# A change to a kernel

A Trainium2 kernel in raw Bass. Each change is traced through the code before it is run; then its result is given, and at the end why.

## The inputs

From the reference program:

~~~python
D_MODEL = 1024
BATCH = 1
SEQ = 512
DEPTH = 1
DEC_BATCH = 1
DEC_SEQ = 1024
PAST_LEN = 128
N_MEM = 256
GRID_W = 64
HEAD_DIM = 64
D_MIX = D_MODEL
D_SGU = D_MIX // 2
SGU_HEADS = D_SGU // HEAD_DIM
D_NA = D_MIX - D_SGU
NA_HEADS = D_NA // HEAD_DIM
D_IN = 2 * D_SGU + 3 * D_NA
CHUNK = 128
NA_KH_MAX = 8
NA_KW = 16
NA_QCOLS = 16
NA_KCOLS = 2 * NA_KW
N_COL_BLOCKS = GRID_W // NA_QCOLS
XA_HEADS = 4
XA_HEAD_DIM = 128
D_XA = XA_HEADS * XA_HEAD_DIM
N_GROUPS = 4
EXPERTS_PER_GROUP = 8
N_EXPERTS = N_GROUPS * EXPERTS_PER_GROUP
TOP_K_IN_GROUP = 2
D_EXPERT = 128
EPS = 1e-6
kernel_name = 'hymba_gmlp_natten_hmoe_encoder'
_drawn_inputs = setup_inputs
def setup_inputs(seed: int = 0) -> dict:
    key = jax.random.key(seed)
    ks = jax.random.split(key, 32)
    nrm = lambda k, shape, s: jax.random.normal(k, shape, jnp.float32) * s
    gain = lambda k, shape: 1.0 + 0.02 * jax.random.normal(k, shape, jnp.float32)
    L = DEPTH
    return {
        'x_prompt': nrm(ks[0], (BATCH, SEQ, D_MODEL), 1.0),
        'x_sample': nrm(ks[1], (DEC_BATCH, DEC_SEQ, D_MODEL), 1.0),
        'mem_prompt': nrm(ks[2], (BATCH, N_MEM, D_MODEL), 1.0),
        'mem_sample': nrm(ks[3], (DEC_BATCH, N_MEM, D_MODEL), 1.0),
        'g_mix': gain(ks[4], (L, D_MODEL)),
        'w_in': nrm(ks[5], (L, D_MODEL, D_IN), D_MODEL ** -0.5),
        'g_sgu_v': gain(ks[6], (L, D_SGU)),
        'sgu_w': nrm(ks[7], (L, SGU_HEADS, CHUNK, CHUNK), CHUNK ** -0.5),
        'sgu_b': 1.0 + nrm(ks[8], (L, SGU_HEADS, CHUNK), 0.02),
        'na_rpb': nrm(ks[9], (L, NA_HEADS, 2 * NA_KH_MAX - 1, 2 * NA_KW - 1), 0.1),
        'g_out_a': gain(ks[10], (L, D_SGU)),
        'g_out_b': gain(ks[11], (L, D_NA)),
        'w_out': nrm(ks[12], (L, D_MIX, D_MODEL), D_MIX ** -0.5),
        'g_xattn': gain(ks[13], (L, D_MODEL)),
        'g_mem': gain(ks[14], (L, D_MODEL)),
        'w_xq': nrm(ks[15], (L, D_MODEL, D_XA), D_MODEL ** -0.5),
        'w_xkv': nrm(ks[16], (L, D_MODEL, 2 * D_XA), D_MODEL ** -0.5),
        'w_xo': nrm(ks[17], (L, D_XA, D_MODEL), D_XA ** -0.5),
        'g_moe': gain(ks[18], (L, D_MODEL)),
        'w_router_group': nrm(ks[19], (L, D_MODEL, N_GROUPS), D_MODEL ** -0.5),
        'w_router_expert': nrm(ks[20], (L, D_MODEL, N_EXPERTS), D_MODEL ** -0.5),
        'w_exp_gate': nrm(ks[21], (L, N_EXPERTS, D_MODEL, D_EXPERT), D_MODEL ** -0.5),
        'w_exp_up': nrm(ks[22], (L, N_EXPERTS, D_MODEL, D_EXPERT), D_MODEL ** -0.5),
        'w_exp_down': nrm(ks[23], (L, N_EXPERTS, D_EXPERT, D_MODEL), D_EXPERT ** -0.5),
        'g_final': gain(ks[24], (D_MODEL,)),
    }
def setup_inputs(seed=0):
    import zlib
    import numpy as np
    out = dict(_drawn_inputs(seed))
    spreads = {}
    factors = {'g_sgu_v': 3.302,
     'sgu_b': 3.382,
     'g_out_a': 2.897,
     'g_out_b': 2.825,
     'g_xattn': 8.0,
     'g_mem': 5.429,
     'g_final': 8.114,
     'g_moe': 8.0}
    for name, (base, spread) in spreads.items():
        noise = np.random.default_rng([zlib.crc32(name.encode()), seed]).standard_normal(out[name].shape)
        drawn = base * np.exp(spread * noise) if base else spread * noise
        out[name] = __import__('jax').numpy.asarray(drawn.astype(out[name].dtype))
    for name, factor in factors.items():
        out[name] = (out[name] * factor).astype(out[name].dtype)
    return out
~~~

## The kernel

This version passes the check below. Parts that the changes do not touch are left out, as marked.

~~~python
import concourse.bass as bass
from concourse import mybir
from contextlib import ExitStack
F32 = mybir.dt.float32
F32R = mybir.dt.float32r
I32 = mybir.dt.int32
ALU = mybir.AluOpType
ACT = mybir.ActivationFunctionType
AX = mybir.AxisListType.X
P = 128
D = 1024
KT = D // P
SEQ_P, SEQ_S = 512, 1024
T = SEQ_P + SEQ_S
NT = T // P
CH = 512
NCH = T // CH
N_MEM = 256
HALF = 512
NH = 8
HD = 64
NPAIR = NH // 2
GW = 64
KC = 32
QC = 16
QROWS = 4
GTOK = QROWS * GW
NKG = T // GTOK
KREL = 12
XH = 4
NG, EPG = 4, 8
NE = NG * EPG
FE = 128
# ... lines 34 to 40 left out
NOVER = (2 * T + NE * (P - 1)) // P - NE
NOVER += 4 - NOVER % 4
NBLK = NE + NOVER
RING = 8
def hymba_encoder(nc, a, y_prompt, y_sample):
    ctx = ExitStack()
    with ctx:
# ... lines 48 to 52 left out
        def at(kb, *shape, dt=F32):
            used[0] += 1
            base = nc.sbuf_base + (-nc.sbuf_base) % 32
            return nc.alloc_sbuf_tensor_at(f"at_{kb}_{used[0]}".replace(".", "_"), [P, *shape], dt, offset=base + int(kb * 1024))[:]
        bank = [ctx.enter_context(nc.psum_tensor(f"bank{i}", [P, 512], F32)) for i in range(8)]
        def dram(name, shape, dt=F32):
            return nc.dram_tensor(name, shape, dt, kind="Internal").ap()
        y_mix = dram("y_mix", [T, 2 * HALF])
# ... lines 61 to 63 left out
        y_exp = dram("y_exp", [NBLK * P, D])
# ... lines 65 to 99 left out
        qk = at(144, NH, T)
        vals = at(0, NKG * 4, HALF)
        q_diag = [at(132 + 2 * j, 4, 2, QROWS, QC) for j in range(2)]
        na_o = [at(136 + j, 4, HD) for j in range(2)]
        na_p = [at(138 + 3 * j, 2, KREL * KC) for j in range(2)]
        na_pT = [at(194 + 3 * j, 2, KREL * KC) for j in range(2)]
        H = at(0, NT, D)
        w_out = [at(48 + 16 * n, KT, HALF) for n in range(2)]
        w_out_hi = [at(kb, KT, HALF, dt=F32R) for kb in (80, 128)]
        w_out_lo = [at(48 + 16 * n, KT, HALF, dt=F32R) for n in range(2)]
        y_cat = [at(96 + 4 * j, D) for j in range(2)]
        x_res = [at(104 + 4 * j, D) for j in range(2)]
        y_T = [at(112 + 4 * j, KT, P) for j in range(2)]
# ... lines 113 to 121 stand in the diff
        w_xq = at(80, KT, HALF)
        w_xo = at(144, XH, D)
        w_xo_hi = at(176, XH, D, dt=F32R)
        w_xo_lo = at(144, XH, D, dt=F32R)
        h_T = at(48, KT, CH)
        q_x = [at(160, XH, CH), at(96 + 24, XH, CH)]
        p_x = [at(72 + 2 * n, 2, N_MEM) for n in range(4)]
        pT_x = at(96, XH, 2, CH)
        o_hi, o_lo = at(64, XH, CH, dt=F32R), at(112, XH, CH, dt=F32R)
        r_T = [at(168 + 4 * j, KT, P) for j in range(2)]
        w_rt = at(202, KT, NG + NE)
        logit = at(203.25, NT, NG + NE)
# ... lines 134 to 137 left out
        zeros = at(206.5, 256)
# ... lines 139 to 153 left out
        before = at(184.25, P)
# ... lines 155 to 178 left out
        vals_here = [sem(f"vals_here_{n}") for n in range(NKG // 2)]
        v_stored, ya_stored = pair("v_stored"), pair("ya_stored")
        na_stored = pair("na_stored")
        const_made, ident_made, fill_made, bias_neg = (sem(n) for n in ("const_made", "ident_made", "fill_made", "bias_neg"))
# ... lines 183 to 190 left out
        hi_made, lo_made = sem("hi_made"), sem("lo_made")
        diag_zero, diag_ready, s_done, s_biased, s_min, p_exp, s_rcp = (
            sem(n) for n in ("diag_zero", "diag_ready", "s_done", "s_biased", "s_min", "p_exp", "s_rcp"))
        pt_done, pt_evac_s, pt_evac_v, o_done, o_evac = (
            sem(n) for n in ("pt_done", "pt_evac_s", "pt_evac_v", "o_done", "o_evac"))
        w_out_here, w_xkv_here, w_xq_here, w_xo_here, w_rt_here = (sem(n) for n in ("w_out_here", "w_xkv_here", "w_xq_here", "w_xo_here", "w_rt_here"))
        y_here, xr_here = pair("y_here"), pair("xr_here")
        yb_ready, yt_done = pair("yb_ready"), pair("yt_done")
        yT_evac, wo_done, h_added = sem("yT_evac"), sem("wo_done"), pair("h_added")
        mem_here = pair("mem_here")
        n_sq, n_eps, n_rs, n_ready, nt_done, nt_evac = (sem(n) for n in ("n_sq", "n_eps", "n_rs", "n_ready", "nt_done", "nt_evac"))
# ... lines 202 to 205 left out
        route, route_exp, exp_done, chosen, route_const, count_done, slot_ready = (
            sem(n) for n in ("route", "route_exp", "exp_done", "chosen", "route_const", "count_done", "slot_ready"))
# ... lines 208 to 213 left out
        y_sent, all_sent, unused_filled = pair("y_sent"), sem("all_sent"), sem("unused_filled")
        f_add, f_out = sem("f_add"), sem("f_out")
        yg_here, out_sent = pair("yg_here"), pair("out_sent")
        TPC = CH // P
        norms = [("mem", n) for n in range(4)] + [("h", t) for t in range(NT)] + [("moe", t) for t in range(NT)]
        groups = []
        stages = []
        def mm(*group):
            stages.append(("mm", len(groups)))
            groups.append(group)
        def T_of(*norm):
            stages.append(("T", norms.index(norm)))
        def interleave(*lists):
            longest = max(len(calls) for calls in lists)
            for n in range(longest):
                for calls in lists:
                    for m in range(n * len(calls) // longest, (n + 1) * len(calls) // longest):
                        calls[m][0](*calls[m][1:])
        def routing_of(tiles):
            calls = [(T_of, "moe", tiles[0])]
            for t, nxt in zip(tiles, tiles[1:]):
                calls += [(mm, "route", t), (T_of, "moe", nxt)]
            return calls + [(mm, "route", tiles[-1])]
        def S(n):
            stages.append(("S", n))
        def PT(n):
            stages.append(("PT", n))
        for n in range(4):
            T_of("mem", n)
        interleave([(mm, "k_mem", h) for h in range(XH)] + [(mm, "v_mem", n) for n in range(4)],
                   [(T_of, "h", n) for n in range(TPC)])
# ... lines 245 to 286 stand in the diff
            sq_at[n] = place["T", n - 2] + 1
        for n in range(1, len(norms)):
            pre_at[n] = place["T", n - 1]
        for n, (kind, t) in enumerate(norms):
            if kind == "moe":
                after = place["mm", groups.index(("xo", t, 1))] + 1
# ... lines 293 to 296 left out
        for k, st in enumerate(stages):
            order += [("sq", n) for n in range(len(norms)) if sq_at[n] == k]
# ... lines 299 to 324 left out
        NSTEP = 2 * NKG
        def na_steps():
            return [(2 * g + n, g, (2 * n, 2 * n + 1)) for g in range(NKG) for n in range(2)]
        def is_first(i, j):
            return isinstance(i, int) and i == 0 and j == 0
        W_UVV_PLACE = {1: 0, 0: 2, 2: 3}
        def split_x(t):
            return 1 if isinstance(t, int) and t == 0 else 3 + t
        def split_xT(n):
            return 3 + NT + (0 if n == 0 else n + 1)
        def split_w_qk(i, j):
            if is_first(i, j):
                return split_xT(0) + 1
            return 3 + NT + NCH + 2 * i + j
        def split_w_out(n):
            return 3 + NT + NCH + NH + n
        def split_y(t):
            return 3 + NT + NCH + NH + 2 + t
        SPLIT_W_XO = split_y(NT)
        def split_o(c, h):
            return SPLIT_W_XO + 1 + XH * c + h
        def make_hi(act, place, hi, x):
            nc.scalar.activation(hi, x, ACT.Copy).then_inc(hi_made, 1)
        def make_lo(dve, place, lo, x, hi):
            dve.wait_ge(hi_made, place + 1)
            nc.vector.tensor_tensor(lo, x, hi.bitcast(F32), ALU.subtract).then_inc(lo_made, 1)
        def split_products(out, terms):
            for k, (w_hi, w_lo, x_hi, x_lo) in enumerate(terms):
# ... lines 353 to 356 left out
        def first_then_loop(eng, n, body):
            body(0)
            with eng.Fori(1, n) as i:
                body(i)
        def tiles(eng, body, pairs=NT // 2):
# ... lines 362 to 377 left out
        def _(sp):
# ... lines 379 to 382 left out
            sp.dma_start(w_uvv[1], w_in[:, :, HALF:2 * HALF]).then_inc(w_in_here[1], 16)
# ... lines 384 to 391 left out
            sp.dma_start(w_uvv[0], w_in[:, :, 0:HALF]).then_inc(w_in_here[0], 16)
            sp.dma_start(w_uvv[2], w_in[:, :, 4 * HALF:5 * HALF]).then_inc(w_in_here[2], 16)
            rpb = a["na_rpb"][0]
            sp.wait_ge(fill_made, 1)
            sp.dma_start(pad_t[0:NH * 15, 39:55], rpb.rearrange("h r c -> (h r) c")[:, 7:23]).then_inc(pad_here, 16)
            sp.wait_ge(pad_here, 16)
            sp.dma_start(rpb_pad, pad_t[0:NH * 15, :]).then_inc(pad_here, 16)
            sp.wait_ge(pad_here, 32)
            sp.wait_ge(fill_made, 2)
            pad = rpb_pad.rearrange("(h r) c -> h r c", r=15)
            spread = 0
            for qc in range(QC):
                dst = bias_src[qc:P:QC]
# ... lines 405 to 415 left out
            def channel_tiles(i):
                for j in range(2):
                    sp.wait_ge(qk_done[j], i)
                    sp.dma_start(w_qk[j], w_in[:, :, bass.ds(2 * HALF + (2 * i + j) * P, P)]).then_inc(w_qk_here[j], 16)
            def spread_bias(h):
                for qr in range(QROWS):
                    p0 = (h % 2) * HD + qr * QC
                    src = bias_src[h * QC:(h + 1) * QC]
                    sp.dma_start(na_bias[p0:p0 + QC, h // 2], src[:, :, 3 - qr:15 - qr]).then_inc(bias_here, 16)
                    sp.dma_start(na_bias_row[p0:p0 + QC, h // 2, :, qr:qr + 8], src[:, :, 3:11]).then_inc(bias_here, 16)
            sp.wait_ge(att_done, NT)
            channel_tiles(0)
            sp.wait_ge(bias_neg, 2)
            for h in range(NH // 2):
                spread_bias(h)
            channel_tiles(1)
            for h in range(NH // 2, NH):
# ... lines 433 to 442 stand in the diff
            for g in range(NKG):
                rows = v_att[g * GTOK:(g + 1) * GTOK].rearrange("(r c) n -> r c n", c=GW)
                for n in range(4):
                    sp.dma_start(vals[:, 4 * g + n], rows[:, COL_START[n]:COL_START[n] + KC]).then_inc(vals_here[g // 2], 16)
# ... lines 447 to 477 stand in the diff
                for j in range(2):
# ... lines 479 to 487 stand in the diff
                one = slice(e, e + 1) if isinstance(e, int) else bass.ds(e, 1)
                sp.dma_start(w_gu[n][:, 0], a["w_exp_gate"][0, one].rearrange("e (k p) f -> p (e k) f", p=P)).then_inc(w_e_here[n], 16)
                sp.dma_start(w_gu[n][:, 1], a["w_exp_up"][0, one].rearrange("e (k p) f -> p (e k) f", p=P)).then_inc(w_e_here[n], 16)
# ... lines 491 to 496 stand in the diff
                sp.wait_ge(n_ready, n + 1)
                sp.dma_start(xn_moe[t * P:(t + 1) * P], hs[n % 2]).then_inc(xn_stored[n % 2], 16)
                if t == TPC - 1:
                    sp.wait_ge(mm_done, n_groups["q", NCH - 1, XH - 1] + 1)
                    for e in (0, 3):
# ... lines 502 to 505 left out
            with sp.Fori(0, NE // RING - 1) as r:
# ... lines 507 to 514 left out
            for t in range(NT):
# ... lines 516 to 519 left out
                for n in range(2):
                    sp.dma_start(y[2 * (t % 2) + n], out_st[t % 2][n * HD:(n + 1) * HD]).then_inc(out_sent[t % 2], 16)
# ... lines 522 to 525 left out
        def _(pool):
# ... lines 527 to 541 left out
            def load_x(rows, i, j):
                pool.wait_ge(xt_done[j], i)
                pool.dma_start(x_in[j], rows).then_inc(x_here[j], 16)
# ... lines 545 to 576 left out
            def head_pair(hp):
                for g in range(NKG):
                    pool.wait_ge(s_done, 2 * (NSTEP * hp + max(2 * g - 2, 0)))
                    for half in range(2):
                        rows = slice(half * HD, (half + 1) * HD)
                        q = qk[rows, hp, g * GTOK:(g + 1) * GTOK].rearrange("p (r n c) -> p n r c", n=4, c=QC)
                        pool.tensor_copy(q_diag[g % 2][rows, :, half], q).then_inc(diag_ready, 1)
# ... lines 584 to 632 left out
        def _(act):
# ... lines 634 to 659 left out
            def tile_work(i, j, last):
# ... lines 661 to 680 left out
                act.dma_start(v_att[bass.ds(t * P, P)], v_st[j]).then_inc(v_stored[j], 16)
# ... lines 682 to 689 left out
                for r in range(2):
                    dst = y_mix[bass.ds(i * GTOK, GTOK), 0:HALF].rearrange("(n r c) d -> n r c d", n=4, r=QROWS)
                    act.dma_start(dst[:, 2 * j + r], y_an[j][r * GW:(r + 1) * GW]).then_inc(ya_stored[j], 16)
# ... lines 693 to 697 left out
            for j in range(2):
                act.wait_ge(ya_stored[j], 16 * 2 * NT // 2)
# ... lines 700 to 710 left out
            def head_pair(hp):
                base = NSTEP * hp
                def exps(s):
                    width = len(NA_GROUPS[s // 2][0]) * P
                    act.wait_ge(s_min, base + s + 1)
                    for n in range(2):
                        p = na_p[s % 2][:, n, 0:width]
                        nc.scalar.activation(p, p, ACT.Exp, bias=na_st[:, 2 * (s % 2) + n:2 * (s % 2) + n + 1], scale=-1.0,
                                             accum_out=na_st[:, 4 + 2 * (s % 2) + n:5 + 2 * (s % 2) + n]).then_inc(p_exp, 1)
                def evac_pT(s):
                    width = len(NA_GROUPS[s // 2][0]) * P
                    act.wait_ge(pt_done, base + s + 1)
                    act.wait_ge(o_done, base + s - 1 if s >= 1 else base)
                    nc.scalar.activation(na_pT[s % 2][:, 0, 0:width], bank[4][:, 0:width], ACT.Copy).then_inc(pt_evac_s, 1)
                for s in range(NSTEP + 1):
                    if s < NSTEP:
# ... lines 727 to 737 stand in the diff
                nc.scalar.activation(yb_junk, y_cat[j][:, HALF:], ACT.Square, scale=HALF ** -0.5,
                                     accum_out=ms[:, j:j + 1]).then_inc(x_sq[j], 1)
            def split_y_tile(i, j):
                t = 2 * i + j
                act.wait_ge(yT_evac, 2 * (t + 1))
# ... lines 743 to 748 stand in the diff
            def out_tile(i, j, last, last_pair):
                if not last_pair:
                    square_y(i + 1, j)
                if not last:
                    split_y_tile(*((i, 1) if j == 0 else (i + 1, 0)))
# ... lines 754 to 764 stand in the diff
                    eng.wait_ge(mm_evac, n_groups["xo", t, 1] + 1)
            act.wait_ge(x_sq[1], NT)
            for what, n in order:
                if what == "sq":
                    wait_source(act, n)
                    if n >= 2:
                        act.wait_ge(nt_done, n - 1)
                    stored = (n - n_norms["moe", 0]) // 2
                    if stored > 0:
                        act.wait_ge(xn_stored[n % 2], 16 * stored)
                    nc.scalar.activation(hs[n % 2], source(n), ACT.Square, scale=D ** -0.5,
# ... lines 776 to 792 left out
                elif what == "PT":
                    c, t, hp = n // 8, (n % 8) // 2, n % 2
                    act.wait_ge(ptx_done, n + 1)
                    if n % 8 == 0 and c > 0:
                        act.wait_ge(mm_done, n_groups["o", c - 1, XH - 1] + 1)
# ... lines 798 to 803 left out
            def expert(b, half, n, r):
# ... lines 805 to 807 left out
                act.wait_ge(y_sent[n % 2], 16 * half)
                nc.scalar.activation(y_st[n % 2][:, 0:HALF], bank[5][:], ACT.Copy).then_inc(y_evac_s, 1)
                act.wait_ge(y_evac_s, b + 1)
                act.wait_ge(y_evac_v, b + 1)
                act.dma_start(y_exp[bass.ds(b * P, P)], y_st[n % 2]).then_inc(y_sent[n % 2], 16)
            expert_blocks(act, expert)
            act.wait_ge(table_ready, 1)
            act.wait_ge(unused_filled, 16 * NOVER)
            overflow_blocks(act, expert)
            used = act.value_load(over_n[0:1, 0:1], min_val=0, max_val=NOVER)
            act.wait_ge(y_sent[0], 16 * (NE // 2) + 16 * ((used + 1) // 2))
            act.wait_ge(y_sent[1], 16 * (NE // 2) + 16 * (used // 2))
# ... lines 820 to 828 left out
        def _(dve):
            nc.vector.memset(pad_t, MASKED).then_inc(fill_made, 1)
            nc.vector.memset(bias_src, MASKED).then_inc(fill_made, 1)
            nc.vector.memset(zeros, 0.0).then_inc(fill_made, 1)
# ... lines 833 to 861 left out
            def tile_work(i, j, last):
# ... lines 863 to 876 left out
                nc.vector.tensor_tensor(mixed.rearrange("p (h d) -> p h d", h=NH), bank[5][:].rearrange("p (h d) -> p h d", h=NH),
                                        sgu_b.unsqueeze(2).to_broadcast([P, NH, HD]), ALU.add).then_inc(mix_bias, 1)
# ... lines 879 to 883 left out
                dve.wait_ge(ya_stored[j], 32 * i)
# ... lines 885 to 889 left out
            for j in range(2):
                dve.wait_ge(ya_stored[j], 16 * 2 * NT // 2)
# ... lines 892 to 903 left out
            dve.wait_ge(bias_here, 16 * 3 * QC + 16 * 2 * NH * QROWS)
            def head_pair(hp):
                base = NSTEP * hp
                def scores(s):
                    keys, first, row_masked = NA_GROUPS[s // 2]
                    width = len(keys) * P
                    kind = s % 2
                    bias = (na_bias_row if row_masked else na_bias)[:, hp, kind:kind + 2, first:first + width // KC]
                    for n in range(2):
                        dve.wait_ge(s_done, 2 * (base + s) + n + 1)
                        if n == 0:
                            dve.wait_ge(pt_done, base + s - 1 if s >= 1 else base)
                        nc.vector.scalar_tensor_tensor(
                            na_p[s % 2][:, n, 0:width].rearrange("p (r c) -> p r c", c=KC),
                            bank[2 * (s % 2) + n][:, 0:width].rearrange("p (r c) -> p r c", c=KC), -NA_SCALE,
                            bias[:, n], ALU.mult, ALU.add).then_inc(s_biased, 1)
                    dve.wait_ge(s_biased, 2 * (base + s + 1))
                    nc.vector.tensor_reduce(na_st[:, 2 * (s % 2):2 * (s % 2) + 2], na_p[s % 2][:, :, 0:width], AX, ALU.min).then_inc(s_min, 1)
                def evac_pT(s):
                    width = len(NA_GROUPS[s // 2][0]) * P
                    dve.wait_ge(p_exp, 2 * (base + s + 1))
                    dve.wait_ge(o_evac, 2 * (base + s - 1) if s >= 1 else 2 * base)
                    nc.vector.reciprocal(na_st[:, 8 + 2 * (s % 2):10 + 2 * (s % 2)], na_st[:, 4 + 2 * (s % 2):6 + 2 * (s % 2)]).then_inc(s_rcp, 1)
                    dve.wait_ge(pt_done, base + s + 1)
                    dve.wait_ge(o_done, base + s - 1 if s >= 1 else base)
                    nc.vector.tensor_copy(na_pT[s % 2][:, 1, 0:width], bank[5][:, 0:width]).then_inc(pt_evac_v, 1)
                def evac_o(s):
                    g = s // 2
                    dve.wait_ge(o_done, base + s + 1)
                    dve.wait_ge(s_rcp, base + s + 1)
                    if s % 2 == 0:
                        dve.wait_ge(na_stored[g % 2], 32 * (3 * hp + g // 2))
                    for half in range(2):
                        rows = slice(half * HD, (half + 1) * HD)
                        o = bank[6 + s % 2][rows, 0:2 * P].rearrange("p (n d) -> p n d", n=2)[:, :, half * HD:(half + 1) * HD]
                        r = na_st[rows, 8 + 2 * (s % 2):10 + 2 * (s % 2)].unsqueeze(2).to_broadcast([HD, 2, HD])
                        nc.vector.tensor_tensor(na_o[g % 2][rows, 2 * (s % 2):2 * (s % 2) + 2], o, r, ALU.mult).then_inc(o_evac, 1)
                for s in range(NSTEP + 2):
                    if s < NSTEP:
                        scores(s)
                    if 1 <= s <= NSTEP:
# ... lines 945 to 954 stand in the diff
            def gain_evac(dst, n, gain, done):
                g = gain[:, 4 * n:4 * n + 4].unsqueeze(2).to_broadcast([P, 4, P])
                nc.vector.tensor_tensor(dst, bank[n][:].rearrange("p (k t) -> p k t", k=4), g, ALU.mult).then_inc(done, 1)
            def evac_yT(i, j):
                dve.wait_ge(yt_done[j], i + 1)
                if not is_first(i, j):
                    dve.wait_ge(wo_done, 2 * i + j - 1)
                for n in range(2):
                    gain_evac(y_T[j][:, 4 * n:4 * n + 4], n, g_out, yT_evac)
            def split_y_tile(i, j):
# ... lines 965 to 970 stand in the diff
            def add_rows(i, j, last, last_pair):
                if not last:
                    nxt = (i, 1) if j == 0 else (i + 1, 0)
                    evac_yT(*nxt)
                    split_y_tile(*nxt)
                if not last_pair:
                    scale_y(i + 1, j)
                t = 2 * i + j
                dve.wait_ge(wo_done, t + 1)
                dve.wait_ge(xr_here[j], 32 * (i + 1))
                for n in range(2):
                    cols = slice(n * HALF, (n + 1) * HALF)
                    nc.vector.tensor_tensor(H[:, t, cols], bank[2 + 2 * j + n][:], x_res[j][:, cols], ALU.add).then_inc(h_added[j], 1)
            out_tiles(dve, add_rows)
# ... lines 985 to 991 stand in the diff
                    dve.wait_ge(nt_done, n + 1)
                    if kind == "mem":
                        dst, gain = mem_T[:, :, t * P:(t + 1) * P], g_mem
                    elif kind == "h":
                        if t % TPC == 0 and t > 0:
                            dve.wait_ge(mm_done, n_groups["q", t // TPC - 1, XH - 1] + 1)
                        dst, gain = h_T[:, :, (t % TPC) * P:(t % TPC + 1) * P], g_xattn
                    else:
                        if t >= 2:
                            dve.wait_ge(mm_done, n_groups["route", t - 2] + 1)
                        dst, gain = r_T[t % 2], g_moe
                    for b in range(2):
                        gain_evac(dst[:, 4 * b:4 * b + 4], b, gain, nt_evac)
                elif what == "mm":
# ... lines 1006 to 1008 left out
                    if kind == "xo":
                        t, half = which
                        cols = slice(half * HALF, (half + 1) * HALF)
                        nc.vector.tensor_tensor(H[:, t, cols], H[:, t, cols], b[:], ALU.add).then_inc(mm_evac, 1)
# ... lines 1013 to 1016 left out
                    elif kind == "route":
                        nc.vector.tensor_copy(logit[:, which[0]], b[:, 0:NG + NE]).then_inc(mm_evac, 1)
                    else:
                        dst = {"k_mem": lambda: k_mem[:, which[0]], "v_mem": lambda: v_mem[:, which[0]],
                               "q": lambda: q_x[which[0] % 2][:, which[1]]}[kind]()
                        nc.vector.tensor_copy(dst, b[:]).then_inc(mm_evac, 1)
# ... lines 1023 to 1040 left out
            def step(ins):
                done[0] += 1
                ins.then_inc(route, 1)
                dve.wait_ge(route, done[0])
# ... lines 1045 to 1155 left out
        def _(pe):
# ... lines 1157 to 1178 left out
            def tile_work(i, j, last):
# ... lines 1180 to 1200 left out
                for h in range(NH):
                    mm = nc.tensor.matmul(bank[5][:, h * HD:(h + 1) * HD], sgu_wT[:, h], v_n[:, h * HD:(h + 1) * HD],
                                          start=True, stop=True)
                mm.then_inc(mix_done, 1)
# ... lines 1205 to 1207 left out
            def channel_tiles(i):
                for j in range(2):
                    pe.wait_ge(lo_made, split_w_qk(i, j) + 1)
                    pe.wait_ge(qk_evac_v[j], 2 * i)
                    pe.wait_ge(qk_evac_s[j], i)
                    for n in range(NCH):
                        c = slice(n * CH, (n + 1) * CH)
                        if is_first(i, j):
                            pe.wait_ge(lo_made, split_xT(n) + 1)
# ... lines 1217 to 1220 left out
            for j in range(2):
                pe.wait_ge(qk_evac_v[j], NH)
                pe.wait_ge(qk_evac_s[j], NH // 2)
            def head_pair(hp):
                base = NSTEP * hp
                def scores(s):
                    g = s // 2
                    keys = NA_GROUPS[g][0]
                    if s % 2 == 0:
                        pe.wait_ge(diag_ready, 2 * (NKG * hp + g + 1))
                    pe.wait_ge(s_biased, 2 * (base + s) - 2 if s >= 1 else 2 * base)
                    for n in range(2):
                        block = 2 * (s % 2) + n
                        q = q_diag[g % 2][:, block].rearrange("p h r c -> p (h r c)")
                        row0 = keys[0] * QROWS
                        k = qk[:, NPAIR + hp].rearrange("p (r c) -> p r c", c=GW)
                        k = k[:, row0:row0 + QROWS * len(keys), COL_START[block]:COL_START[block] + KC]
                        nc.tensor.matmul(bank[2 * (s % 2) + n][:, 0:P * len(keys)], q, k, start=True, stop=True).then_inc(s_done, 1)
                def transpose_p(s):
                    nk = len(NA_GROUPS[s // 2][0])
                    pe.wait_ge(p_exp, 2 * (base + s + 1))
                    pe.wait_ge(pt_evac_s, base + s)
                    pe.wait_ge(pt_evac_v, base + s)
                    for n in range(2):
                        for k in range(nk):
                            last = nc.tensor.transpose(bank[4 + n][:, k * P:(k + 1) * P], na_p[s % 2][:, n, k * P:(k + 1) * P], ident)
                    last.then_inc(pt_done, 1)
                def values(s):
                    keys = NA_GROUPS[s // 2][0]
                    pe.wait_ge(pt_evac_s, base + s + 1)
                    pe.wait_ge(pt_evac_v, base + s + 1)
                    pe.wait_ge(vals_here[keys[-1] // 2], 16 * 4 * 2)
                    pe.wait_ge(vals_here[keys[0] // 2], 16 * 4 * 2)
                    pe.wait_ge(o_evac, 2 * (base + s - 1) if s >= 1 else 2 * base)
                    for n in range(2):
                        for k, kg in enumerate(keys):
                            last = nc.tensor.matmul(bank[6 + s % 2][:, n * P:(n + 1) * P], na_pT[s % 2][:, n, k * P:(k + 1) * P],
                                                    vals[:, 4 * kg + 2 * (s % 2) + n, bass.ds(hp * P, P)],
                                                    start=(k == 0), stop=(k == len(keys) - 1))
                    last.then_inc(o_done, 1)
                for s in range(NSTEP + 2):
                    if s < NSTEP:
                        scores(s)
                    if 1 <= s <= NSTEP:
                        transpose_p(s - 1)
# ... lines 1266 to 1273 stand in the diff
                for k in range(KT):
                    last = nc.tensor.transpose(bank[k // 4][:, (k % 4) * P:(k % 4 + 1) * P], y_cat[j][:, k * P:(k + 1) * P], ident)
                last.then_inc(yt_done[j], 1)
            transpose_y(0, 0)
            def out_tile(i, j, last):
                if j == 0:
                    transpose_y(i, 1)
                elif not last:
                    transpose_y(i + 1, 0)
                t = 2 * i + j
                pe.wait_ge(lo_made, split_y(t) + 1)
                pe.wait_ge(h_added[j], 2 * i)
                for n in range(2):
                    mm = split_products(bank[2 + 2 * j + n][:], [(y_hi[j][:, k], y_lo[j][:, k], w_out_hi[n][:, k], w_out_lo[n][:, k])
                                                                 for k in range(KT)])
                mm.then_inc(wo_done, 1)
            tiles(pe, out_tile)
            for j in range(2):
                pe.wait_ge(h_added[j], NT)
            for what, n in stages:
                if what == "T":
                    pe.wait_ge(n_ready, n + 1)
                    pe.wait_ge(nt_evac, 2 * n)
                    for k in range(KT):
                        last = nc.tensor.transpose(bank[k // 4][:, (k % 4) * P:(k % 4 + 1) * P], hs[n % 2][:, k * P:(k + 1) * P], ident)
                    last.then_inc(nt_done, 1)
                elif what == "mm":
# ... lines 1301 to 1312 left out
                    elif kind == "q":
                        c, h = which
                        pe.wait_ge(w_xq_here, 16)
                        pe.wait_ge(nt_evac, 2 * (n_norms["h", TPC * c + TPC - 1] + 1))
# ... lines 1317 to 1322 left out
                    elif kind == "xo":
                        t, half = which
                        pe.wait_ge(lo_made, SPLIT_W_XO + 1)
                        pe.wait_ge(mm_evac, n_groups["o", t // TPC, XH - 1] + 1)
                        rows, cols = slice(t % TPC * P, (t % TPC + 1) * P), slice(half * HALF, (half + 1) * HALF)
                        split_products(b[:], [(o_hi[:, h, rows], o_lo[:, h, rows], w_xo_hi[:, h, cols], w_xo_lo[:, h, cols])
                                              for h in range(XH)]).then_inc(mm_done, 1)
                        continue
                    else:
                        t = which[0]
                        pe.wait_ge(w_rt_here, 32)
                        pe.wait_ge(nt_evac, 2 * (n_norms["moe", t] + 1))
                        b = b[:, 0:NG + NE]
                        steps = [(r_T[t % 2][:, k], w_rt[:, k]) for k in range(KT)]
                    for k, (w, x) in enumerate(steps):
                        mm = nc.tensor.matmul(b if kind == "route" else b[:], w, x, start=(k == 0), stop=(k == len(steps) - 1))
                    mm.then_inc(mm_done, 1)
                elif what == "S":
                    c, t, hp = n // 8, (n % 8) // 2, n % 2
                    seq = 0 if c * CH < SEQ_P else 1
                    pe.wait_ge(mm_evac, n_groups["q", c, XH - 1] + 1)
                    if n >= 2:
                        pe.wait_ge(px_exp, 2 * (n - 1))
                    for h in (2 * hp, 2 * hp + 1):
                        mm = nc.tensor.matmul(bank[6 + n % 2][:, (h % 2) * N_MEM:(h % 2 + 1) * N_MEM],
                                              q_x[c % 2][:, h, t * P:(t + 1) * P], k_mem[:, h, seq * N_MEM:(seq + 1) * N_MEM],
                                              start=True, stop=True)
                    mm.then_inc(sx_done, 1)
# ... lines 1351 to 1378 left out
            def expert(b, half, n, r):
                pe.wait_ge(xgt_evac, 2 * (b + 1))
                pe.wait_ge(w_e_here[n], 48 * (r + 1))
                for k in range(KT):
                    mm = nc.tensor.matmul(bank[2][:, 0:2 * FE], x_gT[n % 2][:, k], w_gu[n][:, :, k], start=(k == 0), stop=(k == KT - 1))
# ... lines 1384 to 1390 left out
                for k in range(2):
                    mm = nc.tensor.matmul(bank[5 + k][:], act_T[n % 2], w_dn[n][:, k * HALF:(k + 1) * HALF], start=True, stop=True)
# ... lines 1393 to 1414 left out
~~~

## The check

Each version is built for the chip and then run in the instruction-level simulator with its race detector on. The run must end, and the outputs must be finite and agree with the reference within bounds. A version can fail by a data race, a semaphore race, a deadlock, NaN or inf, wrong values, a read of memory that it has not written, or a refusal by the build. The simulator fills memory that was never written with NaN and refuses most reads of bytes that still belong to an earlier tile. The race detector takes semaphore waits and drains, with what follows from them, as order. Queue order serves between TensorE's matmuls and transposes, except in the row-tile case below; on another engine it does not order a compute instruction's write after an earlier compute instruction's read, whatever the distance. It also counts as data races, when nothing orders them, two engines on one PSUM bank and 32-partition quadrant, reads included; two matmuls from different row tiles of one tiling mode into one bank and quadrant; and two Pool instructions in which different Q7 cores both read or both write the same 16 partitions, the cores being counted from each operand's start partition. A wait on an engine's compute instruction covers its earlier compute instructions. Most reads of SBUF or PSUM bytes last written under another tensor's name are refused, padding included.

## Change 1, to the kernel above

~~~diff
--- before.py
+++ after.py
@@ -113,9 +113,9 @@
         y_hi = [at(176 + 4 * j, KT, P, dt=F32R) for j in range(2)]
         y_lo = [at(112 + 4 * j, KT, P, dt=F32R) for j in range(2)]
         yb_junk = at(198, HALF)
-        mem_in = [at(120 + 4 * j, D) for j in range(2)]
+        mem_in = [at(kb, D) for kb in (120, 124, 184, 188)]
         w_xkv = at(144, KT, D)
-        mem_T = at(176, KT, 4 * P)
+        mem_T = at(64, KT, 4 * P)
         k_mem = at(128, XH, 4 * P)
         v_mem = at(136, 4, HALF)
         hs = [at(194 + 4 * j, D) for j in range(2)]
@@ -245,42 +245,31 @@
         for h in range(XH):
             mm("q", 0, h)
         interleave([(S, n) for n in range(4)], [(T_of, "h", TPC + n) for n in range(TPC)])
+        def xo_of(c):
+            return [(mm, "xo", TPC * c + t, half) for t in range(TPC) for half in range(2)]
         for c in range(NCH):
-            if c > 0:
-                for n in range(4):
-                    S(8 * c + n)
-            softmax = []
+            softmax = [] if c == 0 else [(S, 8 * c + n) for n in range(4)]
             for n in range(8):
                 softmax.append((PT, 8 * c + n))
                 if n < 4:
                     softmax.append((S, 8 * c + 4 + n))
-            if c + 1 < NCH:
-                interleave(softmax, [(mm, "q", c + 1, h) for h in range(XH)])
+            if c == 0:
+                interleave(softmax, [(mm, "q", 1, h) for h in range(XH)])
+            elif c + 1 < NCH:
+                interleave(softmax, xo_of(c - 1), [(T_of, "h", TPC * (c + 1) + n) for n in range(TPC)]
+                           + [(mm, "q", c + 1, h) for h in range(XH)])
             else:
-                interleave(softmax, routing_of(range(TPC, 2 * TPC)))
+                interleave(softmax, xo_of(c - 1), routing_of(range(TPC)))
             for h in range(XH):
                 mm("o", c, h)
-            xo = [(mm, "xo", TPC * c + t, half) for t in range(TPC) for half in range(2)]
-            if c == 0:
-                interleave(xo, [(T_of, "h", 2 * TPC + n) for n in range(TPC)])
-            elif c + 1 < NCH:
-                interleave(xo, routing_of(range(TPC)))
-            else:
-                for call in xo[:3]:
-                    call[0](*call[1:])
-                last = 2 * TPC
-                T_of("moe", last)
-                for n, call in enumerate(xo[3:]):
-                    call[0](*call[1:])
-                    if n == 1:
-                        mm("route", last)
-                        T_of("moe", last + 1)
-                    elif n == 3:
-                        mm("route", last + 1)
-                        T_of("moe", last + 2)
-                mm("route", last + 2)
-                T_of("moe", last + 3)
-                mm("route", last + 3)
+        xo, last = xo_of(NCH - 1), 2 * TPC
+        interleave(xo, routing_of(range(TPC, 2 * TPC)) + [(T_of, "moe", last), (mm, "route", last)])
+        T_of("moe", last + 1)
+        mm("route", last + 1)
+        T_of("moe", last + 2)
+        mm("route", last + 2)
+        T_of("moe", last + 3)
+        mm("route", last + 3)
         place = {st: n for n, st in enumerate(stages)}
         sq_at, pre_at = {0: 0, 1: 0}, {0: 0}
         for n in range(2, len(norms)):
@@ -433,10 +422,6 @@
                 spread_bias(h)
             with sp.Fori(2, NH // 2) as i:
                 channel_tiles(i)
-            sp.wait_ge(fill_made, 3)
-            for b in range(NE, NBLK):
-                sp.dma_start(y_exp[b * P:(b + 1) * P].rearrange("p (a c) -> p a c", c=256),
-                             zeros.unsqueeze(1).to_broadcast([P, D // 256, 256])).then_inc(unused_filled, 16)
             for j in range(2):
                 sp.wait_ge(v_stored[j], 16 * NT // 2)
                 sp.wait_ge(qk_done[j], NH // 2)
@@ -447,31 +432,44 @@
             for n in range(2):
                 cols = a["w_out"][0][:, n * HALF:(n + 1) * HALF]
                 sp.dma_start(w_out[n], cols.rearrange("(k p) n -> p k n", p=P)).then_inc(w_out_here, 16)
+            def store_group(hp, g):
+                sp.wait_ge(o_evac, 4 * (NKG * hp + g + 1))
+                for half in range(2):
+                    dst = y_mix[g * GTOK:(g + 1) * GTOK, bass.ds(HALF + (2 * hp + half) * HD, HD)]
+                    sp.dma_start(dst.rearrange("(n q) d -> q n d", n=4),
+                                 na_o[g % 2][half * HD:(half + 1) * HD]).then_inc(na_stored[g % 2], 16)
             def head_pair(hp):
                 for g in range(NKG):
-                    sp.wait_ge(o_evac, 4 * (NKG * hp + g + 1))
-                    for half in range(2):
-                        dst = y_mix[g * GTOK:(g + 1) * GTOK, bass.ds(HALF + (2 * hp + half) * HD, HD)]
-                        sp.dma_start(dst.rearrange("(n q) d -> q n d", n=4),
-                                     na_o[g % 2][half * HD:(half + 1) * HD]).then_inc(na_stored[g % 2], 16)
-            first_then_loop(sp, NPAIR, head_pair)
-            for j in range(2):
-                sp.wait_ge(na_stored[j], 16 * 2 * NPAIR * NKG // 2)
-                sp.wait_ge(ya_stored[j], 16 * 2 * NT // 2)
+                    store_group(hp, g)
+            head_pair(0)
+            with sp.Fori(1, NPAIR - 1) as hp:
+                head_pair(hp)
+            for g in range(NKG - 1):
+                store_group(NPAIR - 1, g)
             def load_rows(i, j, x_rows):
-                sp.wait_ge(yt_done[j], i)
+                if not (isinstance(i, int) and i == 0):
+                    sp.wait_ge(yt_done[j], i)
                 sp.dma_start(y_cat[j], y_mix[bass.ds((2 * i + j) * P, P)]).then_inc(y_here[j], 16)
-                sp.wait_ge(h_added[j], 2 * i)
+                if not (isinstance(i, int) and i == 0):
+                    sp.wait_ge(h_added[j], 2 * i)
                 x_rows = x_rows.rearrange("(r n c) d -> n r c d", n=4, c=QC)
                 for n in range(2):
                     sp.dma_start(x_res[j][n * HD:(n + 1) * HD], x_rows[2 * j + n]).then_inc(xr_here[j], 16)
             for j in range(2):
+                sp.wait_ge(ya_stored[j], 16 * 2 * NT // 2)
+            sp.wait_ge(na_stored[0], 32 * (3 * (NPAIR - 1) + 1))
+            sp.wait_ge(s_biased, 2 * NPAIR * NSTEP)
+            for j in range(2):
                 load_rows(0, j, a["x_prompt"][0][0:GTOK])
+            store_group(NPAIR - 1, NKG - 1)
+            for j in range(2):
+                sp.wait_ge(na_stored[j], 16 * 2 * NPAIR * NKG // 2)
             sp.dma_start(w_xkv, a["w_xkv"][0].rearrange("(k p) n -> p k n", p=P)).then_inc(w_xkv_here, 16)
             sp.dma_start(w_rt[:, :, 0:NG], a["w_router_group"][0].rearrange("(k p) n -> p k n", p=P)).then_inc(w_rt_here, 16)
             sp.dma_start(w_rt[:, :, NG:], a["w_router_expert"][0].rearrange("(k p) n -> p k n", p=P)).then_inc(w_rt_here, 16)
-            for j in range(2):
-                sp.dma_start(mem_in[j], a["mem_prompt"][0][j * P:(j + 1) * P]).then_inc(mem_here[j], 16)
+            for n, rows in enumerate((a["mem_prompt"][0], a["mem_sample"][0])):
+                for j in range(2):
+                    sp.dma_start(mem_in[2 * n + j], rows[j * P:(j + 1) * P]).then_inc(mem_here[j], 16)
             for j in range(2):
                 load_rows(1, j, a["x_prompt"][0][GTOK:2 * GTOK])
             with sp.Fori(2, NT // 2) as i:
@@ -479,9 +477,6 @@
                     load_rows(i, j, a["x_sample"][0][bass.ds(i * GTOK - SEQ_P, GTOK)])
             sp.wait_ge(wo_done, NT)
             sp.dma_start(w_xq, a["w_xq"][0].rearrange("(k p) n -> p k n", p=P)).then_inc(w_xq_here, 16)
-            for j in range(2):
-                sp.wait_ge(n_ready, j + 1)
-                sp.dma_start(mem_in[j], a["mem_sample"][0][j * P:(j + 1) * P]).then_inc(mem_here[j], 16)
             def load_expert(e, n, used):
                 if used is not None:
                     sp.wait_ge(y_done, used)
@@ -491,6 +486,10 @@
                 sp.dma_start(w_dn[n], a["w_exp_down"][0, one].rearrange("e p d -> (e p) d")).then_inc(w_e_here[n], 16)
             sp.wait_ge(mm_done, 2 * XH)
             sp.dma_start(w_xo, a["w_xo"][0].rearrange("(k p) n -> p k n", p=P)).then_inc(w_xo_here, 16)
+            sp.wait_ge(fill_made, 3)
+            for b in range(NE, NBLK):
+                sp.dma_start(y_exp[b * P:(b + 1) * P].rearrange("p (a c) -> p a c", c=256),
+                             zeros.unsqueeze(1).to_broadcast([P, D // 256, 256])).then_inc(unused_filled, 16)
             first_moe = n_norms["moe", 0]
             for n in range(first_moe, len(norms)):
                 t = norms[n][1]
@@ -727,11 +726,7 @@
                         exps(s)
                     if s >= 1:
                         evac_pT(s - 1)
-            head_pair(0)
-            act.wait_ge(w_out_here, 32)
-            make_hi(act, split_w_out(0), w_out_hi[0], w_out[0])
-            with act.Fori(1, NPAIR) as hp:
-                head_pair(hp)
+            first_then_loop(act, NPAIR, head_pair)
             def square_y(i, j):
                 act.wait_ge(y_here[j], 16 * (i + 1))
                 act.wait_ge(x_sq[1 - j], NT // 2 + i + j)
@@ -743,6 +738,8 @@
                 make_hi(act, split_y(t), y_hi[j], y_T[j])
             for j in range(2):
                 square_y(0, j)
+            act.wait_ge(w_out_here, 32)
+            make_hi(act, split_w_out(0), w_out_hi[0], w_out[0])
             act.wait_ge(pt_done, NPAIR * NSTEP)
             make_hi(act, split_w_out(1), w_out_hi[1], w_out[1])
             split_y_tile(0, 0)
@@ -754,11 +751,11 @@
             out_tiles(act, out_tile)
             def source(n):
                 kind, t = norms[n]
-                return mem_in[n % 2] if kind == "mem" else H[:, t]
+                return mem_in[n] if kind == "mem" else H[:, t]
             def wait_source(eng, n):
                 kind, t = norms[n]
                 if kind == "mem":
-                    eng.wait_ge(mem_here[n % 2], 16 * (n // 2 + 1))
+                    eng.wait_ge(mem_here[n % 2], 32)
                 elif kind == "h":
                     eng.wait_ge(h_added[t % 2], 2 * (t // 2 + 1))
                 else:
@@ -945,10 +942,7 @@
                         evac_pT(s - 1)
                     if s >= 2:
                         evac_o(s - 2)
-            head_pair(0)
-            make_lo(dve, split_w_out(0), w_out_lo[0], w_out[0], w_out_hi[0])
-            with dve.Fori(1, NPAIR) as hp:
-                head_pair(hp)
+            first_then_loop(dve, NPAIR, head_pair)
             def scale_y(i, j):
                 dve.wait_ge(x_rs[j], NT // 2 + i + 1)
                 nc.vector.tensor_scalar(y_cat[j][:, HALF:], y_cat[j][:, HALF:], rs[:, j:j + 1], None, ALU.mult).then_inc(yb_ready[j], 1)
@@ -965,6 +959,7 @@
                 make_lo(dve, split_y(2 * i + j), y_lo[j], y_T[j], y_hi[j])
             for j in range(2):
                 scale_y(0, j)
+            make_lo(dve, split_w_out(0), w_out_lo[0], w_out[0], w_out_hi[0])
             evac_yT(0, 0)
             make_lo(dve, split_w_out(1), w_out_lo[1], w_out[1], w_out_hi[1])
             split_y_tile(0, 0)
@@ -985,7 +980,7 @@
             for what, n in order:
                 if what == "pre":
                     dve.wait_ge(n_rs, n + 1)
-                    src = mem_in[n % 2] if norms[n][0] == "mem" else H[:, norms[n][1]]
+                    src = mem_in[n] if norms[n][0] == "mem" else H[:, norms[n][1]]
                     nc.vector.tensor_scalar(hs[n % 2], src, rs[:, 4 + n % 2:5 + n % 2], None, ALU.mult).then_inc(n_ready, 1)
                 elif what == "T":
                     kind, t = norms[n]
@@ -1266,8 +1261,7 @@
                     if s >= 2:
                         values(s - 2)
             first_then_loop(pe, NPAIR, head_pair)
-            for j in range(2):
-                pe.wait_ge(na_stored[j], 16 * 2 * NPAIR * NKG // 2)
+            pe.wait_ge(o_evac, 2 * NPAIR * NSTEP)
             def transpose_y(i, j):
                 pe.wait_ge(yb_ready[j], i + 1)
                 pe.wait_ge(yT_evac, 2 * (2 * i + j))
~~~

### Trace

1. Hunks in order.
- Maps: `mem_in` becomes four 4 KiB buffers at 120, 124, 184, 188; `mem_T` (16 KiB) moves from 176 to 64.
- Stages: `xo` of chunk c-1 is interleaved with the softmax of chunk c; routing moves one chunk later.
- SP: the `y_exp` fill moves down past the `w_xo` load. `store_group` is split out, and the last one (hp 3, g 5) now comes after `load_rows(0, j)`. New waits are `ya_stored`, `na_stored[0]` and `s_biased`. All four `mem_in` loads sit together.
- ACT: `make_hi` of `w_out[0]` moves from after `head_pair(0)` to after `square_y(0, j)`; the `mem` source waits 32.
- DVE: `make_lo` of `w_out[0]` moves after `scale_y`; `pre` reads `mem_in[n]`.
- PE: two `na_stored` waits are replaced by `o_evac` at `2 * NPAIR * NSTEP`.

2. `mem_T` at 64..80 KiB covers `w_out_lo[1]` (64..80), `p_x` (72..80) and `o_hi` (64..72). DVE writes `mem_T` after `dve.wait_ge(nt_done, n + 1)`. That increment is on a PE transpose after all `out_tile` matmuls, so the reads of `w_out_lo[1]` are over. `p_x` and `o_hi` belong to stages after every `k_mem` and `v_mem` matmul on PE. Their own evacuation waits are partly left out, but the stage order is sound.

3. `mem_in[2]` and `mem_in[3]` cover 184..192. `y_hi` ends at 184. `qk` is 8*1536*4 = 48 KiB, 144..192. The loads follow `sp.wait_ge(na_stored[j], 16 * 2 * NPAIR * NKG // 2)`, which needs all `o_evac`, thus all values and, by PE order, all scores. The Pool copies out of `qk` precede the scores through `diag_ready`. `w_xo_hi` (176..192) comes after `w_xo_here`, whose load waits `mm_done` 8. Those groups need `nt_evac` of all four mem norms, which closes it. `before` (184.25) was under the old `mem_T` too; its writer is in left-out lines.

4. `mem_here[n % 2]` at 32: two DMAs increment each by 16, total 32, and only the full total is awaited. Both loads on that semaphore have then landed.

5. Does `na_stored[0] >= 32 * (3 * 3 + 1)` = 320 mean that hp 3, g 0 has landed? Three earlier pairs give 3*3*32 = 288, g 0 gives 320. The g 2 store could mix its increments in, but DVE's `evac_o(4)` first waits `na_stored[0]` for 32*(9 + 1) = 320 before writing `na_o[0]`, and the g 2 store needs that `o_evac`. So 320 comes from g 0 alone. Tiles 0 and 1 are rows 0..255, exactly group 0, so the early `y_mix` read gets complete DRAM rows.

6. `load_rows(0, j)` writes `y_cat` (96..104) and `x_res` (104..112). `vals` is 0..48, `q_diag` 132..136, `na_o` 136..138, `na_p` 138..144, so none is hit. The buffers in left-out lines, probably the biases, are covered if only the score reads use them: `s_biased` at 2*4*12 = 96 covers all such reads.

7. What did the old order guarantee beyond `y_mix`? Old SP waited for both `na_stored` totals before the first `load_rows`, so `y_here` at 16 meant that every read of `na_o` was done. ACT's `square_y(0, j)` waits `y_here[j]` 16, and everything after it on ACT inherited that. In the new order `y_here` implies that SP passed `o_evac` for g 4 (4*(18 + 5) = 92), `na_stored[0]` 320, the `ya_stored` totals and `s_biased` 96. It does not imply `o_evac` 96, nor the store of g 5.

8. ACT after `square_y(0, 0)` and `square_y(0, 1)`:
`act.wait_ge(w_out_here, 32)`, `make_hi(act, split_w_out(0), w_out_hi[0], w_out[0])`, `act.wait_ge(pt_done, NPAIR * NSTEP)`, `make_hi(act, split_w_out(1), w_out_hi[1], w_out[1])`.
`w_out_hi[0]` is 80..96. `w_out_hi[1]` is at 128 with KT*HALF*4 = 16 KiB, so 128..144. It covers `q_diag`, `na_o[0]` (136..137), `na_o[1]` (137..138) and `na_p`.

9. Question: what orders that write after the last uses of `na_o`? `pt_done` 48 says that the last P transposes are finished, which frees `na_p` and (PE order) `q_diag`. After it there still come `evac_pT(11)`, `values(11)`, and DVE's `evac_o(11)`, which writes `na_o[1][rows, 2:4]`. Then SP waits `o_evac` 96 and issues the DMA that reads `na_o[1]`. ACT's own last attention step, `evac_pT(11)`, waits `o_done` only to 36 + 10 = 46. `make_hi` itself has no wait: its body is one `activation`.

10. Could another chain close it? ACT sees `y_here` (step 7), `w_out_here` (loaded before the stores), `pt_done` 48 and its own `x_sq`. None carries `o_evac` 95 or 96, or `na_stored[1]` 384. The new PE wait on `o_evac` reaches ACT only through `yt_done` and `yT_evac`, which `split_y_tile` takes after this `make_hi`. So ACT's write of 137..138 KiB is unordered with DVE's last writes there and with the DMA read of g 5. DMA completion comes only with the full semaphore count, as the Trainium skill's DMA page says, so issue of the g 5 store proves nothing.

11. Are these really conflicting bytes? `na_o[1]` is written on all 128 partitions in two halves, and `w_out_hi[1]` spans all partitions. The overlap is 1 KiB per partition in each buffer, so the conflict is real.

12. Split counters: ACT still emits `w_out(0)` then `w_out(1)` with no split between, and DVE follows that order, so the places agree. DVE's `scale_y` waits `x_rs`, which needs only `square_y`; no cycle appears.

13. PE's new `o_evac` 96 frees all attention banks before `transpose_y` writes banks 0 and 1. The last `scores` readers are covered as well, since DVE's `s_biased` precedes `o_evac`.

14. Stages: at c = 1, `xo` of chunk 0 reads `o_hi`/`o_lo` before `o` of chunk 1 in PE order. At c = 2, routing of tiles 0..3 follows `xo` of chunk 0 done at c = 1. In the tail, T moe 8 stands at index 8 of 10, after `xo` (8, 1) at index 1. The bank choice for the groups is left out.

15. The moved fill still precedes ACT's `unused_filled` wait and needs only `fill_made` 3. Whether `zeros` survives until then rests on left-out maps.

16. Ranking: the race on `na_o` under `w_out_hi[1]` is met at the end of attention, before the norm stages, and lacks an ordering edge on every schedule. The late DMA might also read bytes under another name if ACT gets there first, but the missing order itself should be reported as a data race. The forecast is a data race.

Verdict before the run: it fails with a data race (chance of passing: 5 in 100).

### Result

The version failed with a data race.

~~~text
RaceCondition: Single-core race (core 0)
WRITE(at_198_73_121) without proper synchronization with prior op READ(at_197_55_103) which is PE instruction #2183, but this WRITE is only synchronized with PE instructions through #2176.
Prior Instruction I-7145 :  PE Matmult out=[dt.float32@bank7_set+128:[[512, 128], [1, 128]]] in=[dt.float32@at_0_47_95_set:R[PE_tmp_7006][[12288, 128], [1, 128]], dt.float32@at_197_55_103_set+384:[[768, 128], [1, 128]]] start_tensor_calc=True stop_tensor_calc=False tile_size=(128, 128) tile_position=(0, 0) 
Current Instruction I-2424 : ACT Activation wait:S[x_sq_1]>=6 out=[dt.float32@at_198_73_121_set:[[512, 128], [1, 512]], dt.float32@at_192_5_2_50_set+64:[[224, 128], [1, 1]]] in=[dt.float32@at_96_63_111_set+512:[[1024, 128], [1, 512]], 0, 0.04419417382415922, 0] func=ActivationFunctionType.Square  update:S[x_sq_0]++1
~~~

## Trying a fix

The WRITE is ACT's `Square` into `yb_junk` in `square_y(0, 0)` (wait `x_sq_1` >= 6). The READ is PE #2183, a `values` matmul into bank 7 reading `na_pT[1]` at +384; ACT is ordered only through PE #2176. `na_pT[1]` is 3 KiB from 197, so it ends at 200; `yb_junk` is 198..200. ACT's tail waits only for `pt_done`, and for `o_done` up to 47 - 1 = 46. The final `values(11)` used to be covered through `y_here`, issued after both `na_stored` totals. The moved `load_rows(0, j)` removed that. A repair must give ACT `o_done` 48 before the first square. The same lost order exposes `na_o[1]` below `w_out_hi[1]`, which the `na_stored[1]` total of 384 closes; the patch waits for both totals there. Waits on ACT keep the early loads.

~~~diff
--- before.py
+++ after.py
@@ -737,4 +737,5 @@
                 act.wait_ge(yT_evac, 2 * (t + 1))
                 make_hi(act, split_y(t), y_hi[j], y_T[j])
+            act.wait_ge(o_done, NPAIR * NSTEP)
             for j in range(2):
                 square_y(0, j)
@@ -742,4 +743,6 @@
             make_hi(act, split_w_out(0), w_out_hi[0], w_out[0])
             act.wait_ge(pt_done, NPAIR * NSTEP)
+            for j in range(2):
+                act.wait_ge(na_stored[j], 16 * 2 * NPAIR * NKG // 2)
             make_hi(act, split_w_out(1), w_out_hi[1], w_out[1])
             split_y_tile(0, 0)
~~~

`o_done` 48 follows every read of `na_pT`, and the two totals of 384 follow every write and store of `na_o`, so both overlaps are closed. Neither wait can form a cycle: the last store needs only `o_evac` 96, which DVE reaches before it needs ACT's squares. The main risk is a second fault in left-out lines, such as the life of `zeros`, the banks of the reordered groups or the expert loads. A pass is more likely than not. Chance of passing: 72 in 100.

The patched version passed the check.

The run confirms that the patched version passes the check; it was not run on a chip. The patch cures the fault by ordering the reuse of the bytes. It gives up overlap of the first squares with the last `values`. This pass by itself does not prove the `na_stored` waits alone. "needs only `o_evac` 96" is false: SP first passes `ya_stored`, `na_stored[0]` 320 and `s_biased` 96, none needing ACT's squares. "A repair must give ACT `o_done` 48" is too strong: any order that puts the first square after the last `values` closes this overlap, and so would a place for `yb_junk` on bytes that no earlier unordered access touches. The forecast's second-fault risks guessed at left-out lines.

## Why change 1 failed

The deciding rule is the checker's: semaphore waits and what follows from them are order, and a wait on a PE instruction covers that instruction and the earlier ones, but no later one. Before the change, `y_here` carried `o_evac` 96 to ACT, and with it every `values`. A chip can be harmed too (not run): the Trainium skill's architecture page calls unsynchronised access to the same memory a real hazard, and squares could replace probabilities before PE reads them.

The trace in hindsight. The forecast was right, but by a wrong cause. Step 7 decided it: `y_here` no longer implied `o_evac` 96. Step 7 put the danger only in "everything after it on ACT", and step 8 began "ACT after `square_y(0, 0)`"; the output of `square_y` itself was never mapped.

False: step 16, "the race on `na_o` under `w_out_hi[1]` is met at the end of attention", ranked as the one met first; the message names `square_y(0, 0)`, which is earlier on ACT.

The `na_o[1]` race of steps 8 to 11 holds by the printed code, though no run showed it. The patched version does not have it: ACT waits both `na_stored` totals before that `make_hi`. Steps 3, 12 and 15 rest partly on left-out lines. Step 1 also lists `ya_stored` among SP's new waits; the diff only moves that wait, while `na_stored[0]` at 320 and `s_biased` are new. Nothing in the verdict rests on this.

To carry over. When a load is moved ahead of a phase's final stores, list every buffer that its waiters write, scratch outputs of the first waiter included, and check each address range against the phase's last reads and writes, those of DMAs still in flight included.
